# A change to a kernel

A Trainium2 kernel in Tile. Each change is traced through the code before it is run; then its result is given, and at the end why.

## The inputs

From the reference program:

~~~python
D_MODEL = 1024
BATCH = 1
SEQ = 512
DEPTH = 1
N_META = 16
GDN_HEADS = 8
GDN_DK = 128
GDN_DV = 128
CONV_WIDTH = 4
CHUNK = 64
ATT_HEADS = 8
ATT_KV_HEADS = 2
ATT_HD = 128
ATT_GROUP = ATT_HEADS // ATT_KV_HEADS
IDX_HEADS = 8
IDX_HD = 64
TOPK_MAX = 256
Q_BLOCK = 128
ROPE_THETA = 10000.0
D_FF = 4 * D_MODEL
EPS = 1e-6
GDN_QK_W = GDN_HEADS * GDN_DK
GDN_V_W = GDN_HEADS * GDN_DV
ATT_Q_W = ATT_HEADS * ATT_HD
ATT_KV_W = ATT_KV_HEADS * ATT_HD
SPLITS = (GDN_QK_W, GDN_QK_W, GDN_V_W, GDN_V_W, GDN_HEADS, GDN_HEADS,
          ATT_Q_W, ATT_KV_W, ATT_KV_W, IDX_HEADS * IDX_HD, IDX_HD, IDX_HEADS,
          D_MODEL, D_MODEL)
N_IN = sum(SPLITS)
kernel_name = "hybrid_gdn_dsa_gated_block"
_drawn_inputs = setup_inputs
def setup_inputs(seed: int = 0) -> dict:
    key = jax.random.key(seed)
    ks = jax.random.split(key, 20)
    f32 = jnp.float32
    def nrm(k, shape, scale):
        return jax.random.normal(k, shape, f32) * scale
    def gain(k, shape):
        return 1.0 + 0.02 * jax.random.normal(k, shape, f32)
    dt = jnp.exp(jax.random.uniform(ks[5], (DEPTH, GDN_HEADS), f32, math.log(1e-3), math.log(1e-1)))
    return {
        "x": jax.random.normal(ks[0], (BATCH, SEQ, D_MODEL), f32),
        "meta_tokens": nrm(ks[1], (N_META, D_MODEL), 1.0),
        "pre_mix_norm": gain(ks[2], (DEPTH, D_MODEL)),
        "w_in": nrm(ks[3], (DEPTH, D_MODEL, N_IN), D_MODEL ** -0.5),
        "conv_w": nrm(ks[4], (DEPTH, CONV_WIDTH, 2 * GDN_QK_W + GDN_V_W), CONV_WIDTH ** -0.5),
        "a_log": jnp.log(jax.random.uniform(ks[6], (DEPTH, GDN_HEADS), f32, 1.0, 16.0)),
        "dt_bias": jnp.log(jnp.expm1(dt)),
        "gdn_norm": gain(ks[7], (DEPTH, GDN_DV)),
        "w_branch_gdn": nrm(ks[8], (DEPTH, GDN_V_W, D_MODEL), GDN_V_W ** -0.5),
        "w_branch_dsa": nrm(ks[9], (DEPTH, ATT_Q_W, D_MODEL), ATT_Q_W ** -0.5),
        "w_out": nrm(ks[10], (DEPTH, D_MODEL, D_MODEL), D_MODEL ** -0.5),
        "post_mix_norm": gain(ks[11], (DEPTH, D_MODEL)),
        "pre_mlp_norm": gain(ks[12], (DEPTH, D_MODEL)),
        "w_up": nrm(ks[13], (DEPTH, D_MODEL, D_FF), D_MODEL ** -0.5),
        "w_down": nrm(ks[14], (DEPTH, D_FF, D_MODEL), D_FF ** -0.5),
        "post_mlp_norm": gain(ks[15], (DEPTH, D_MODEL)),
    }
def setup_inputs(seed=0):
    import zlib
    import numpy as np
    out = dict(_drawn_inputs(seed))
    spreads = {}
    factors = {'gdn_norm': 3.797, 'post_mix_norm': 3.79, 'pre_mlp_norm': 13.824, 'post_mlp_norm': 17.705}
    for name, (base, spread) in spreads.items():
        noise = np.random.default_rng([zlib.crc32(name.encode()), seed]).standard_normal(out[name].shape)
        drawn = base * np.exp(spread * noise) if base else spread * noise
        out[name] = __import__('jax').numpy.asarray(drawn.astype(out[name].dtype))
    for name, factor in factors.items():
        out[name] = (out[name] * factor).astype(out[name].dtype)
    return out
~~~

## The kernel

This version passes the check below. Parts that the changes do not touch are left out, as marked.

~~~python
import math
from contextlib import ExitStack
import numpy as np
import concourse.bass as bass
import concourse.tile as tile
from concourse import mybir
from concourse._compat import with_exitstack
F32 = mybir.dt.float32
F32R = mybir.dt.float32r
I32 = mybir.dt.int32
AF = mybir.ActivationFunctionType
ALU = mybir.AluOpType
AX = mybir.AxisListType
PSUM = bass.MemoryType.PSUM
DRAM = bass.MemoryType.DRAM
P = 128
D = 1024
KT = D // P
NM = 16
L = 512
T = NM + L
HT = T // 2
NH = 8
NT = L // P
DFF = 4096
EPS = 1e-6
BIG = 1e30
TOPK = 128
IDX_H = 8
IDX_D = 64
S4 = {"a": 4 * T, "b": 4 * L}
@with_exitstack
def hybrid_block(ctx: ExitStack, tc: tile.TileContext, io: dict):
    nc = tc.nc
    V, S, G, TE = nc.vector, nc.scalar, nc.gpsimd, nc.tensor
    def pool(name, bufs=1, stack=ctx, **kw):
        return stack.enter_context(tc.tile_pool(name=name, bufs=bufs, **kw))
    def f(ap):
        return ap.bitcast(F32)
    cst = pool("cst")
    wp = pool("wp")
    wk = pool("wk")
    pp = pool("pp", bufs=3, space=PSUM)
# ... lines 44 to 46 left out
    slots = pool("slots", stack=gctx)
    nctx = ExitStack()
    npool = pool("npool", stack=nctx, side="right")
    def ptile(name, p=None):
        return (p or pp).tile([P, 512], F32, tag="ps", name=name)
    def stile(name):
        return ptile(name, sp)
    def const(name, shape, dt=F32, tag=None):
        return cst.tile(shape, dt, tag=tag or name, name=name)
    ident = const("ident", [P, P])
    G.memset(ident, 0.0)
    G.affine_select(ident, ident, pattern=[[-1, P]], compare_op=ALU.not_equal, fill=1.0, base=0, channel_multiplier=1)
    tri1 = wk.tile([P, 2, P], F32, tag="tb", name="tri1", bufs=2)
# ... lines 60 to 73 left out
    def wload(src, n, name, room=None):
        raw = wp.tile([P, 1024], F32, tag="raw", name=f"raw_{name}", bufs=2)
        nc.sync.dma_start(raw[:, :n], src)
        if room is None:
            room = [wp.tile([P, 1024], F32R, tag="hl", name=f"{x}_{name}", bufs=5) for x in ("hi", "lo")]
        hi, lo = room
        S.copy(hi[:, :n], raw[:, :n])
        V.tensor_tensor(lo[:, :n], raw[:, :n], f(hi[:, :n]), ALU.subtract)
        return hi, lo
    def rsqrt(out, a, shape, tag):
        p, n = shape
        y, t, h = (wk.tile([P, 40], F32, tag=f"rs_{x}", name=f"{x}_{tag}")[:p, :n] for x in "yth")
# ... lines 86 to 95 left out
    def negabs(out, a):
        V.tensor_scalar(out.bitcast(I32), a.bitcast(I32), -(2**31), None, ALU.bitwise_or)
    def tokcols(t):
        return (0, NM) if t == 0 else (NM + (t - 1) * P, P)
    nhi = npool.tile([P, KT, T], F32R, name="nhi")
    nlo = npool.tile([P, KT, T], F32R, name="nlo")
    rb = const("rb", [P, T])
    sqs = wk.tile([P, T], F32, tag="ca", name="sqs", bufs=2)
    xr = slots.tile([P, KT, T], F32, tag="s1", name="xr")
    sq = [slots.tile([P, 4096], F32, tag=("s5", "s6")[x], name=f"sq{x}")[:, : 4 * T].rearrange("p (k t) -> p k t", t=T) for x in range(2)]
# ... lines 106 to 117 left out
    def token_scales():
# ... lines 119 to 128 left out
        def rows():
            pb, pc = stile("pb"), stile("pc")
            for t in range(5):
                c, n = tokcols(t)
                dg = wk.tile([P, P], F32, tag="cb", name=f"dg{t}", bufs=2)
                V.tensor_scalar(dg[:n, :n], ident[:n, :n], rn[:n, t : t + 1], None, ALU.mult)
                if t:
                    TE.matmul(pb[:, c - NM : c - NM + n], ones, dg, start=True, stop=True)
                else:
                    TE.matmul(pc[:, :n], ones[:n, :], dg[:n, :n], start=True, stop=True)
            S.copy(rb[:, :NM], pc[:, :NM])
            S.copy(rb[:, NM:], pb)
        return rn, rows
    marks, todo = [], []
    def later(keep=0, part=None):
        while len(todo) > keep:
            if part is None:
                todo.pop(0)()
            else:
                with tc.issue_after(marks[part].ins):
                    todo.pop(0)()
# ... lines 150 to 180 left out
    def small(name, n=5):
        return const(name, [P, n, NH])
# ... lines 183 to 212 left out
    egc, egl, kts = small("egc"), small("egl"), small("kts")
# ... lines 214 to 220 left out
    gts = wk.tile([32, P + NM], F32, tag="cb", name="gts", bufs=2)
    V.tensor_copy(gts[:, 0:P], gtp[:32, 0:P])
    V.tensor_copy(gts[:NH, P : P + NM], gtp[:NH, P : P + NM])
    gcd = dr.tile([32, P], F32, name="gcd")
    gcdm = dr.tile([NH, NM], F32, name="gcdm")
    G.dma_start(gcd, gts[:, 0:P])
    G.dma_start(gcdm, gts[:NH, P : P + NM])
    E = slots.tile([P, 32, P], F32, tag="s2", name="E")
    for h in range(NH):
        G.dma_start(E[:, 4 * h : 4 * h + 4, :], gcd.rearrange("(o j h) c -> h o j c", o=1, h=NH)[h].broadcast_to([P, NT, P]))
    zsp = cst.tile([P, 1024], F32, tag="st", name="zsp", bufs=2)[:NM]
# ... lines 232 to 235 left out
    def decay_abs(h):
        e = E[:, 4 * h : 4 * h + 4, :]
        V.tensor_tensor(e, e, gc[:, 1:5, h : h + 1].to_broadcast([P, NT, P]), ALU.subtract)
        negabs(e, e)
    silu = []
    def conv(g, c0, parts_of, out, name, wide=False):
        if wide:
            both = wk.tile([P, 2, T], F32, tag="tb", name=f"cb_{name}", bufs=2)
            cv, y = both[:, 0, :], both[:, 1, : T - c0]
        else:
            cv = wk.tile([P, T], F32, tag="cv", name=f"cv_{name}", bufs=2)
            y = wk.tile([P, T], F32, tag="y", name=f"cy_{name}", bufs=2)[:, : T - c0]
# ... lines 248 to 258 left out
    kT = slots.tile([P, NH, T], F32, tag="s1", name="kT")
# ... lines 260 to 263 left out
    LD = 4 * (32 * P + 32)
    ld = [dr.tile([16, LD], F32, name=f"ld{x}") for x in range(2)]
    lam = slots.tile([P, 4096], F32, tag="s6", name="lam")
    lhs = slots.tile([P, 32, P], F32, tag="s3", name="lhs")
    lt = lam[:, 0:1024].rearrange("p (r s) -> p r s", s=32)
    XL = lam[:, 1024:3072].rearrange("p (i c) -> p i c", c=64)
    L1 = lam[:, 3072:4096].rearrange("p (i c) -> p i c", c=32)
    def keys(h):
        w = wload(io["w_k"][h], 1024, f"k{h}")
        parts = proj_a(w, f"k{h}")
        later(1, 0)
        sq = conv(8 + h, 0, parts, kT[:, h, :], f"k{h}", wide=h % 4 > 1)
        S.activation(sq, kT[:, h, :], AF.Square)
        todo.append(lambda: key_norms(h, sq))
    def key_norms(h, sq):
        ps = stile(f"kss{h}")
        for t in range(5):
            c, n = tokcols(t)
            TE.matmul(ps[:n, t : t + 1], sq[:, c : c + n], one, start=True, stop=True)
        x = h // 4
        S.copy(ssk[:, x, 1:5, h % 4], ps[:, 1:5])
        S.copy(ssk[:NM, x, 0, h % 4 : h % 4 + 1], ps[:NM, 0:1])
    def products(x):
        nonlocal last_exp
        h0 = 4 * x
# ... lines 289 to 310 left out
        with tc.issue_after(rd.ins):
            for q in range(2):
                r1, r2 = slice(64 * q, 64 * q + 32), slice(64 * q + 32, 64 * q + 64)
                G.tensor_copy(L1[r2, ii, :], lhs[r2, ii, r1])
            G.tensor_copy(XL[64:128, ii, :], lhs[64:128, ii, 0:64])
# ... lines 316 to 321 left out
    def products_lead():
        gpm = stile("gpm")
        for h in range(NH):
            TE.matmul(gpm[:NM, h * NM : (h + 1) * NM], kT[:, h, 0:NM], kT[:, h, 0:NM], start=True, stop=True)
        for h in range(NH):
            V.scalar_tensor_tensor(Lmm[:, h, :], gpm[:NM, h * NM : (h + 1) * NM], a1[:NM, 0, h : h + 1], Em[:, h, :], ALU.mult, ALU.mult)
    xd = dr.tile([32, 4, 32, 32], F32, name="xd")
    yd = dr.tile([32, 4, 32, 32], F32, name="yd")
    lm_ = dr.tile([NH, NM, NM], F32, name="lm_")
    ym_ = dr.tile([NH, NM, NM], F32, name="ym_")
    def substitute(nlane, n, lt, x, tmp):
        G.memset(x, 0.0)
        G.memset(x.rearrange("p a b -> p (a b)")[:, 0 : n * n : n + 1], 1.0)
        for s in range(n - 1):
            a, b = n - 1 - s, s + 1
            tv = tmp[:, : a * b].rearrange("p (a b) -> p a b", b=b)
            V.tensor_tensor(tv, lt[:, s + 1 :, s : s + 1].to_broadcast([nlane, a, b]), x[:, s : s + 1, :b].to_broadcast([nlane, a, b]), ALU.mult)
            V.tensor_tensor(x[:, s + 1 :, :b], x[:, s + 1 :, :b], tv, ALU.subtract)
            yield
        V.tensor_copy(tmp.rearrange("p (a b) -> p a b", b=n), x.rearrange("p a b -> p b a"))
    Ym = const("Ym", [NM, NH, NM])
    Y = [slots.tile([P, S4[x]], F32, tag=f"s4{x}", name=f"Y{x}")[:, :2048].rearrange("p (i c) -> p i c", c=P) for x in "ab"]
    def inverse():
        lx, ltmp = (wk.tile([P, 1024], F32, tag="tb", name=f"sub{x}", bufs=2) for x in range(2))
# ... lines 346 to 348 left out
        G.memset(XL[0:32, :, 32:64], 0.0)
        yield from substitute(P, 32, lt, xl, ltmp)
        G.dma_start(yd.rearrange("i b r s -> (i b) (r s)"), ltmp)
        G.dma_start(xd.rearrange("i b r s -> (i b) (r s)"), lx)
        for b in (2, 0, 1, 3):
            r = slice(32 * b, 32 * b + 32)
            for x in range(2):
                G.dma_start(Y[x][r, :, r], yd[16 * x : 16 * x + 16, b].rearrange("i s c -> s i c"))
            if b < 3:
                G.dma_start((XL[r, :, r] if b < 2 else L1[r]), xd[:, b].rearrange("i r s -> r i s"))
        yield
        zl, zx = (zsp[:NH, o : o + 256].rearrange("p (a b) -> p a b", b=NM) for o in (0, 256))
        G.dma_start(zl, lm_)
        zt = zsp[:NH, 512:768]
        yield from substitute(NH, NM, zl, zx, zt)
        G.dma_start(ym_.rearrange("h s c -> h (s c)"), zt)
        G.dma_start(Ym, ym_.rearrange("h s c -> s h c"))
    inv = inverse()
    def advance(n):
        for _ in range(n):
            next(inv, None)
    vb = slots.tile([P, 32, P], F32, tag="s5", name="vb")
    vbm = cst.tile([NM, NH, P], F32, tag="st", name="vbm", bufs=2)
    for h in range(NH):
# ... lines 373 to 376 left out
        if h == 1:
            products(1)
            products_lead()
            G.dma_start(lm_.rearrange("h r s -> r h s"), Lmm)
            G.affine_select(E, E, pattern=[[0, 32], [1, P]], compare_op=ALU.is_ge, fill=0.0, base=0, channel_multiplier=-1)
        advance(3 if h > 3 else 0)
        def value_rows(h=h, vT=vT):
            ps, pm = stile(f"vtp{h}"), stile(f"vtm{h}")
            for j in range(NT):
                TE.transpose(ps[:, j * P : (j + 1) * P], vT[:, NM + j * P : NM + (j + 1) * P], ident)
            TE.transpose(pm[:NM, 0:P], vT[:, 0:NM], ident)
            for j in range(NT):
                S.mul(vb[:, 4 * h + j, :], ps[:, j * P : (j + 1) * P], a2[:, 1 + j, h : h + 1])
            S.mul(vbm[:, h, :], pm[:NM, 0:P], a2[:NM, 0, h : h + 1])
        todo.append(value_rows)
    qT = slots.tile([P, NH, L], F32, tag="s3", name="qT")
    ssq = const("ssq", [P, NT, NH])
    for h in range(NH):
# ... lines 395 to 400 left out
        def scores(h=h, q=q, sq=sq):
            ps = stile(f"qss{h}")
            for j in range(NT):
                TE.matmul(ps[:, j : j + 1], sq[:, j * P : (j + 1) * P], one, start=True, stop=True)
            S.copy(ssq[:, :, h], ps[:, 0:NT])
            pa = stile(f"qk{h}")
            for j in range(NT):
                c = j * P
                TE.matmul(pa[:, c : c + P], kT[:, h, NM + c : NM + c + P], q[:, c : c + P], start=True, stop=True)
            e = E[:, 4 * h : 4 * h + 4, :]
            V.tensor_tensor(e, pa.rearrange("p (j c) -> p j c", c=P), e, ALU.mult)
# ... lines 412 to 420 left out
    def rows_part(pt, pairs, lhs, t, cs, first=True, last=True):
        for i, (c, (hi, lo)) in enumerate(pairs):
            for kk in range(2):
                lh, ll = lhs(2 * c + kk, t)
                whi, wlo = (a.rearrange("p (k d) -> p k d", k=2)[:, kk, cs] for a in (hi, lo))
                beg, end = first and i + kk == 0, last and i == len(pairs) - 1 and kk == 1
                TE.matmul(pt, lh, whi, start=beg, stop=False)
                TE.matmul(pt, lh, wlo, start=False, stop=False)
                TE.matmul(pt, ll, whi, start=False, stop=end)
    def proj_half(src, name, lhs, evac, chunks=4, room=lambda: None, order=range(NT)):
        pts = [stile(f"{name}{t}") for t in range(4)]
        for c in range(chunks):
            w = wload(src[c], 1024, f"{name}{c}", room())
            for t in order:
                rows_part(pts[t], [(c, w)], lhs, t, slice(0, 512), c == 0, c == chunks - 1)
        for t in order:
            evac(pts[t], t)
    def proj_rows(src, name, lhs, evac, done, more, room):
        proj_half(src[0], f"{name}a", lhs, lambda pt, t: evac(pt, t, 0, 512, 0))
        ws = [(c, wload(src[1, c], 1024, f"{name}b{c}", room[c])) for c in range(4)]
        for t in range(NT):
            pt = ptile(f"{name}b{t}")
            rows_part(pt, ws, lhs, t, slice(0, 512))
            evac(pt, t, 512, 512, 1)
            done(t, 2)
            if t:
                more(t - 1)
        more(NT - 1)
    gnh = const("gnh", [P, P])
    G.dma_start(gnh, io["gdn_norm"].broadcast_to([P, P]))
    zn = slots.tile([P, NT, D], F32, tag="s6", name="zn")
    def z_products():
        for hf in range(4):
            ws = [wload(io["w_z"][hf, c], 1024, f"z{hf}{c}") for c in range(2)]
            for t in range(NT):
                pt = ptile(f"pb_z{hf}{t}")[:, :256]
                ts = slice(NM + t * P, NM + (t + 1) * P)
                for k in range(KT):
                    whi, wlo = (a[:, (k % 4) * 256 : (k % 4) * 256 + 256] for a in ws[k // 4])
# ... lines 460 to 462 left out
                    if k % (KT // 2) == KT // 2 - 1 and k < KT - 1:
                        yield mm
                zg = wk.tile([P, T], F32, tag=("y", "cv")[t % 2], name=f"zg{hf}{t}", bufs=2)[:, :256]
                S.activation(zg, pt, AF.Silu, scale=rn[:, 1 + t : 2 + t])
                V.tensor_tensor(
                    zn[:, t, hf * 256 : hf * 256 + 256].rearrange("p (a b) -> p a b", b=P), zg.rearrange("p (a b) -> p a b", b=P),
                    gnh.rearrange("p (o b) -> p o b", o=1).to_broadcast([P, 2, P]), ALU.mult,
                )
                yield mm
    zgen = z_products()
    filled = None
    def fill(n):
        nonlocal filled
        for _ in range(n):
            filled = next(zgen, filled)
    def behind():
        return tc.issue_after(filled.ins) if filled is not None else ExitStack()
    fill(5)
    Mt = wk.tile([P, 1024], F32, tag="tb", name="Mt", bufs=2)
    for half in range(2):
        pm, py = stile(f"pm{half}"), stile(f"py{half}")
        with behind():
            for q in range(2):
                r1, r2 = slice(64 * q, 64 * q + 32), slice(64 * q + 32, 64 * q + 64)
                for i in range(16):
                    e = half * 16 + i
                    TE.matmul(pm[r1, 32 * i : 32 * i + 32], L1[r2, e, :], Y[half][r2, i, r2], start=True, stop=True)
        fill(1)
        for q in range(2):
            r1 = slice(64 * q, 64 * q + 32)
            S.copy(Mt[r1, half * 512 : half * 512 + 512], pm[r1, :])
        with behind():
            for q in range(2):
                r1 = slice(64 * q, 64 * q + 32)
                for i in range(16):
                    e = half * 16 + i
                    TE.matmul(py[r1, 32 * i : 32 * i + 32], (L1 if q else XL)[r1, e, 0:32], Mt[r1, 32 * e : 32 * e + 32], start=True, stop=True)
        fill(1)
        for q in range(2):
            r1, r2 = slice(64 * q, 64 * q + 32), slice(64 * q + 32, 64 * q + 64)
            S.mul(Y[half][r1, :, r2], py[r1, :].rearrange("p (a b) -> p a b", b=32), -1.0)
        V.transpose(XL[32:64, half * 16 : half * 16 + 16, 0:32], Y[half][0:32, :, 32:64])
    for qd in range(4):
        pm, py = stile(f"pm2{qd}"), stile(f"py2{qd}")
        M2 = wk.tile([64, 512], F32, tag="tb", name=f"M2{qd}", bufs=2)
        with behind():
            for i in range(8):
                e = qd * 8 + i
                TE.matmul(pm[:64, 64 * i : 64 * i + 64], XL[64:128, e, :], Y[e // 16][64:128, e % 16, 64:128], start=True, stop=True)
        S.copy(M2[:, :512], pm[:64, :])
        fill(1 if qd < 3 else 0)
        with behind():
            for i in range(8):
                e = qd * 8 + i
                TE.matmul(py[:64, 64 * i : 64 * i + 64], XL[0:64, e, :], M2[:, 64 * i : 64 * i + 64], start=True, stop=True)
        S.mul(Y[qd // 2][0:64, qd % 2 * 8 : qd % 2 * 8 + 8, 64:128], py[:64, :].rearrange("p (a b) -> p a b", b=64), -1.0)
    fill(99)
    def ktok(cols, n, col, h0, name):
        ps = stile(f"ktp{name}")
        for i in range(4):
            TE.transpose(ps[:n, i * P : (i + 1) * P], kT[:, h0 + i, cols], ident)
        kt = wk.tile([P, 512], F32, tag="cc", name=f"kt{name}", bufs=2)[:n].rearrange("p (a b) -> p a b", b=P)
        V.tensor_tensor(kt, ps[:n].rearrange("p (a b) -> p a b", b=P), kts[:n, col, h0 : h0 + 4].rearrange("p (a o) -> p a o", o=1).to_broadcast([n, 4, P]), ALU.mult)
        return kt
    def hs(i):
        return slice(i * P, (i + 1) * P)
    def recurrence():
        st = cst.tile([P, NH, P], F32, tag="st", name="st_m", bufs=2)
        grp = (0, 4)
        kt = [ktok(slice(0, NM), NM, 0, h0, f"m{h0}") for h0 in grp]
        for a, h0 in enumerate(grp):
            pw, pu = stile(f"pwm{h0}"), stile(f"pum{h0}")
            for i in range(4):
                TE.matmul(pw[:NM, hs(i)], Ym[:, h0 + i, :], vbm[:, h0 + i, :], start=True, stop=True)
            wsb = wk.tile([P, 512], F32, tag="cb", name=f"wm{h0}", bufs=2)[:NM]
            S.copy(wsb, pw[:NM, :])
            for i in range(4):
                TE.matmul(pu[:, hs(i)], kt[a][:, i, :], wsb[:, hs(i)], start=True, stop=True)
            S.copy(st[:, h0 : h0 + 4, :].rearrange("p a b -> p (a b)"), pu)
        for j in range(NT):
            last = j == NT - 1
            c = slice(NM + j * P, NM + (j + 1) * P)
            st2 = None if last else cst.tile([P, NH, P], F32, tag="st", name=f"st_{j}", bufs=2)
            sso = wk.tile([P, NH], F32, tag="sso", name=f"sso{j}", bufs=2)
            osb = wk.tile([P, NH, P], F32, tag="tb", name=f"osb{j}", bufs=2)
            pk, R, pw, wsb, kt = {}, {}, {}, {}, {}
            for h0 in grp:
                pk[h0] = stile(f"pk{j}{h0}")
                for i in range(4):
                    TE.matmul(pk[h0][:, hs(i)], kT[:, h0 + i, c], st[:, h0 + i, :], start=True, stop=True)
            for h0 in grp:
                R[h0] = wk.tile([P, 512], F32, tag="ca", name=f"R{j}{h0}", bufs=2)
                for i in range(4):
                    h = h0 + i
                    V.scalar_tensor_tensor(R[h0][:, hs(i)], pk[h0][:, hs(i)], a3[:, 1 + j, h : h + 1], vb[:, 4 * h + j, :], ALU.mult, ALU.add)
            for h0 in grp:
                pw[h0] = stile(f"pw{j}{h0}")
                for i in range(4):
                    TE.matmul(pw[h0][:, hs(i)], Y[h0 // 4][:, 4 * i + j, :], R[h0][:, hs(i)], start=True, stop=True)
                wsb[h0] = wk.tile([P, 512], F32, tag="cb", name=f"w{j}{h0}", bufs=2)
                S.copy(wsb[h0], pw[h0])
            for h0 in grp:
                pq = stile(f"pq{j}{h0}")
                for i in range(4):
                    TE.matmul(pq[:, hs(i)], qT[:, h0 + i, j * P : (j + 1) * P], st[:, h0 + i, :], start=True, stop=True)
                for i in range(4):
                    S.mul(osb[:, h0 + i, :], pq[:, hs(i)], egc[:, 1 + j, h0 + i : h0 + i + 1])
            if not last:
                kt = [ktok(c, P, 1 + j, h0, f"{j}{h0}") for h0 in grp]
                for a, h0 in enumerate(grp):
                    pu = stile(f"pu{j}{h0}")
                    for i in range(4):
                        TE.matmul(pu[:, hs(i)], kt[a][:, i, :], wsb[h0][:, hs(i)], start=True, stop=True)
                    for i in range(4):
                        h = h0 + i
                        V.scalar_tensor_tensor(st2[:, h, :], st[:, h, :], egl[:, 1 + j, h : h + 1], pu[:, hs(i)], ALU.mult, ALU.add)
            for h0 in grp:
                po = stile(f"po{j}{h0}")
                for i in range(4):
                    TE.matmul(po[:, hs(i)], E[:, 4 * (h0 + i) + j, :], wsb[h0][:, hs(i)], start=True, stop=True)
                o = osb[:, h0 : h0 + 4, :].rearrange("p a b -> p (a b)")
                V.tensor_tensor(o, po, o, ALU.add)
                sq = R[h0]
                S.activation(sq, o, AF.Square)
                V.tensor_reduce(sso[:, h0 : h0 + 4], sq.rearrange("p (a b) -> p a b", b=P), AX.X, ALU.add)
            st = st2
            V.tensor_tensor(sso, sso, rqq[:, j, :], ALU.mult)
            V.tensor_scalar(sso, sso, EPS, None, ALU.add)
            ro = wk.tile([P, NH], F32, tag="ro", name=f"ro{j}", bufs=2)
            rsqrt(ro, sso, (P, 8), f"o{j}")
            V.tensor_tensor(ro, ro, rq[:, j, :], ALU.mult)
            for h in range(NH):
                z = zn[:, j, hs(h)]
                V.scalar_tensor_tensor(z, osb[:, h, :], ro[:, h : h + 1], z, ALU.mult, ALU.mult)
    with tc.high_priority(offset=600):
        recurrence()
    def split(hi, lo, src):
        S.copy(hi, src)
        V.tensor_tensor(lo, src, f(hi), ALU.subtract)
    def rope_tables(name):
        tb = wk.tile([P, 2, T], F32, tag="tb", name=f"tb_{name}", bufs=2)
        nc.sync.dma_start(tb, io[name])
        for i in range(2):
            V.tensor_tensor(tb[:, i, :], tb[:, i, :], rb, ALU.mult)
        return tb
    def rope(parts, tb, half, base, out, name, np_=P):
        for pt, c, n in parts:
            u = wk.tile([P, T], F32, tag="y", name=f"ru_{name}{c}", bufs=2)
            b = base + c
            for s in range(0, np_, half):
                d = s ^ half
                S.copy(u[d : d + half, :n], pt[s : s + half, :n])
            V.tensor_tensor(u[:np_, :n], u[:np_, :n], tb[:np_, 1, b : b + n], ALU.mult)
            o = out[:np_, c : c + n]
            V.tensor_tensor(o, pt[:np_, :n], tb[:np_, 0, b : b + n], ALU.mult)
            V.tensor_tensor(o, o, u[:np_, :n], ALU.add)
    tbi = rope_tables("rope_i")
    ik = cst.tile([P, 2, T], F32R, tag="st", name="ik", bufs=2)
    ikr = wk.tile([P, T], F32, tag="cv", name="ikr", bufs=2)
    rope([(misc, 0, T)], tbi, 32, 0, ikr, "ik", np_=64)
    for o in (0, 64):
        S.copy(ik[o : o + 64, 0, :], ikr[:64, :])
    for o in (0, 64):
        V.tensor_tensor(ik[o : o + 64, 1, :], ikr[:64, :], f(ik[0:64, 0, :]), ALU.subtract)
    iq = slots.tile([P, 8, L], F32R, tag="s1", name="iq")
    def index_queries(m):
        w = wload(io["w_iq"][m], 1024, f"iq{m}")
        r = wk.tile([P, T], F32, tag="cv", name=f"iqr{m}", bufs=2)[:, :L]
        rope(proj_a(w, f"iq{m}", full=False), tbi, 32, NM, r, f"iq{m}")
        for x in range(2):
            a, b = slice(64 * x, 64 * x + 64), slice(64 - 64 * x, 128 - 64 * x)
            S.copy(iq[a, 2 * m + x, :], r[a])
            V.tensor_tensor(iq[b, 2 * m + x, :], r[a], f(iq[a, 2 * m + x, :]), ALU.subtract)
    wi = small("wi", NT)
# ... lines 637 to 639 left out
    ak = slots.tile([P, S4["a"]], F32R, tag="s4a", name="ak").rearrange("p (x g t) -> p x g t", x=2, g=2)
    mask = slots.tile([P, S4["b"]], F32, tag="s4b", name="mask")[:, : sum(nks)]
    def index_scores(i):
# ... lines 643 to 645 left out
        for h in range(IDX_H):
            qs = slice(i * P, (i + 1) * P)
            r = wk.tile([P, T], F32, tag="ca", name=f"ir{i}{h}", bufs=2)[:, :nk]
            for o, n in parts:
                ps = stile(f"is{i}{h}{o}")
                TE.matmul(ps[:, :n], iq[:, h, qs], ik[:, 0, o : o + n], start=True, stop=False)
                TE.matmul(ps[:, :n], iq[:, h, qs], ik[:, 1, o : o + n], start=False, stop=True)
# ... lines 653 to 657 left out
        tail = acc[:, nk - P : nk]
        G.affine_select(tail, tail, pattern=[[-1, P]], compare_op=ALU.is_ge, fill=-BIG, base=0, channel_multiplier=1)
    def gate(wname, m, out):
        w = wload(io[wname][m], 1024, f"{wname}{m}")
        ((pt, _, _),) = proj_a(w, f"{wname}{m}", full=False)
        V.tensor_tensor(out, pt, rb[:, NM:], ALU.mult)
        S.activation(out, out, AF.Tanh, scale=0.5)
    yhi = slots.tile([P, NH, L], F32R, tag="s3", name="yhi")
    ylo = slots.tile([P, NH, L], F32R, tag="s2", name="ylo")
    mg = slots.tile([P, KT, L], F32, tag="s5", name="mg")
    def gdn_rows():
        for h in range(NH):
            ps = stile(f"yt{h}")
            for j in range(NT):
                TE.transpose(ps[:, j * P : (j + 1) * P], zn[:, j, h * P : (h + 1) * P], ident)
            split(yhi[:, h, :], ylo[:, h, :], ps)
    def gate_a(m):
        gate("w_ga", m, mg[:, m, :])
    def branch_a(m):
        w = wload(io["w_bg"][m], 1024, f"bg{m}")
        ((pt, _, _),) = proj_a(w, f"bg{m}", moving=(yhi, ylo, 0), full=False)
        V.scalar_tensor_tensor(mg[:, m, :], mg[:, m, :], 1.0, pt, ALU.add, ALU.mult)
# ... lines 680 to 683 left out
    av = [cst.tile([P, 5, 256], F32R, tag="st", name=f"av{x}", bufs=2) for x in range(2)]
    V.memset(misc, 0.0)
    S.copy(av[0][0:96, 4, :], misc[:, 0:256])
    for g in range(2):
        w = wload(io["w_ak"][g], 1024, f"ak{g}")
        r = wk.tile([P, T], F32, tag="cv", name=f"akr{g}", bufs=2)
        rope(proj_a(w, f"ak{g}"), tba, 64, 0, r, f"ak{g}")
        split(ak[:, 0, g, :], ak[:, 1, g, :], r)
    for g in range(2):
        w = wload(io["w_av"][g], 1024, f"av{g}")
        vT = wk.tile([P, T], F32, tag="cv", name=f"avT{g}", bufs=2)
        for pt, c, n in proj_a(w, f"av{g}"):
            V.tensor_tensor(vT[:, c : c + n], pt[:, :n], rb[:, c : c + n], ALU.mult)
        ps, pm = stile(f"avp{g}"), stile(f"avm{g}")
        for t in range(4):
            TE.transpose(ps[:, t * P : (t + 1) * P], vT[:, NM + t * P : NM + (t + 1) * P], ident)
        TE.transpose(pm[:NM, 0:P], vT[:, 0:NM], ident)
        gs = slice(g * P, (g + 1) * P)
        split(av[0][:, 0:4, gs], av[1][:, 0:4, gs], ps.rearrange("p (a b) -> p a b", b=P))
        S.copy(av[0][0:NM, 4, gs], pm[:NM, 0:P])
        S.copy(av[0][32 : 32 + NM, 4, gs], pm[:NM, 0:P])
        V.tensor_tensor(av[0][64 : 64 + NM, 4, gs], pm[:NM, 0:P], f(av[0][0:NM, 4, gs]), ALU.subtract)
    aq = []
    def queries(g, r_):
        if r_ == 0:
            aq.append(slots.tile([P, 2, 4, L], F32R, tag=("s6", "s3")[g], name=f"aq{g}"))
        w = wload(io["w_aq"][4 * g + r_], 1024, f"aq{g}{r_}")
        query_done(g, r_, proj_a(w, f"aq{g}{r_}", full=False))
    def query_done(g, r_, parts):
        a = aq[g]
        r = wk.tile([P, T], F32, tag="cv", name=f"aqr{g}{r_}", bufs=2)[:, :L]
        rope(parts, tba, 64, NM, r, f"aq{g}{r_}")
        split(a[:, 0, r_, :], a[:, 1, r_, :], r)
    for r_ in range(4):
        queries(0, r_)
    for i in range(NT):
        nk = nks[i]
        mk = mask[:, offs[i] : offs[i] + nk]
        m8 = wk.tile([P, 8], F32, tag="m8", name=f"m8{i}", bufs=2)
        if i == 0:
            rev = wk.tile([P, 512], F32, tag="cc", name="rev", bufs=2)[:, :nk]
# ... lines 725 to 737 left out
    lms = slots.tile([P, 2, 4, T], F32, tag="s1", name="lms")
    scale = float(P) ** -0.5
    pm3 = [wk.tile([P, 512], F32R, tag="cc", name=f"pm3{x}", bufs=2)[0:96, :] for x in range(2)]
    for x in range(2):
        S.copy(pm3[x], misc[:, 0:512])
    sgb = slots.tile([P, KT, L], F32, tag="s2", name="sgb")
    aq.append(slots.tile([P, 2, 4, L], F32R, tag="s3", name="aq1"))
# ... lines 745 to 764 left out
    def dense_piece():
        nonlocal passed
        passed = next(dense, passed)
    def after_piece():
        return tc.issue_after(passed.ins) if passed is not None else ExitStack()
    def softmax(g, i):
# ... lines 771 to 775 left out
        mx = wk.tile([P, 3, 4], F32, tag="mx", name=f"mx{i}{g}", bufs=2)
# ... lines 777 to 792 left out
        nm, sm, rs = (wk.tile([P, 4], F32, tag=x, name=f"{x}{i}{g}", bufs=2) for x in ("nm", "sm", "rs"))
# ... lines 794 to 800 left out
    def weigh(g, po, t, ph, pl):
        gs = slice(g * P, (g + 1) * P)
        if pl is None:
            TE.matmul(po, av[0][0:96, 4, gs], ph, start=False, stop=True)
        else:
            TE.matmul(po, av[0][:, t, gs], ph, start=(t == 0), stop=False)
            TE.matmul(po, av[0][:, t, gs], pl, start=False, stop=False)
            TE.matmul(po, av[1][:, t, gs], ph, start=False, stop=False)
    def values(g, i, lm):
# ... lines 810 to 812 left out
        held = []
        for t in range(i + 2):
# ... lines 815 to 828 left out
            else:
                ph = wk.tile([P, 512], F32R, tag="ca", name=f"ph{i}{g}{t}", bufs=2)
                pl = wk.tile([P, 512], F32R, tag="cb", name=f"pl{i}{g}{t}", bufs=2)
# ... lines 832 to 837 left out
    for _ in range(2):
# ... lines 839 to 847 left out
    for _ in dense:
# ... lines 849 to 852 left out
    mhi = slots.tile([P, KT, L], F32R, tag="s1", name="mhi")
    mlo_ = [slots.tile([P, S4[x]], F32R, tag=f"s4{x}", name=f"mlo{x}")[:, :2048].rearrange("p (k t) -> p k t", t=L) for x in "ab"]
    mlo = [mlo_[k // 4][:, k % 4, :] for k in range(KT)]
    for m in range(KT):
# ... lines 857 to 865 left out
        tm = wk.tile([P, T], F32, tag="y", name=f"tm{m}", bufs=2)[:, :L]
# ... lines 867 to 869 left out
    h2 = slots.tile([P, NT, D], F32, tag="s3", name="h2")
    gx = slots.tile([P, 4, D], F32, tag="s5", name="gx")
# ... lines 872 to 877 left out
    xs = slots.tile([P, NT, D], F32, tag="s6", name="xs")
# ... lines 879 to 881 left out
    def rms(out, a, t, sc_, name):
        v = wk.tile([P, 1], F32, tag="rv", name=f"rv_{name}", bufs=2)
        if a.shape[-1] > 1:
            V.reduce_sum(v, a, axis=AX.X)
            a = v
        V.tensor_scalar(v, a, sc_, EPS, ALU.mult, ALU.add)
        rsqrt(out, v, (P, 1), name)
    def mix_done(t, n):
        r1 = wk.tile([P, 1], F32, tag="r1", name=f"r1{t}", bufs=2)
        rms(r1, ss2[:, t, :n], t, 0.25 / D, f"mix{t}")
        V.tensor_scalar(r1, r1, 0.5, None, ALU.mult)
        for b in range(2):
            x = slice(512 * b, 512 * b + 512)
            V.scalar_tensor_tensor(h2[:, t, x], h2[:, t, x], r1, xs[:, t, x], ALU.mult, ALU.add)
    bop = {x: mp.tile([P, 2, 4, 256], F32R, name=f"bop{x}") for x in ("B11", "B21", "B22", "T1")}
    F = [cst.tile([P, 1024], F32, tag="st", name=f"F0{x}", bufs=2) for x in range(2)] + [wk.tile([P, 1024], F32, tag="tb", name=f"F1{x}", bufs=2) for x in range(2)]
    def fblock(b, t):
        return F[2 * b + t // 2][:, 512 * (t % 2) : 512 * (t % 2) + 512].rearrange("p (k t) -> p k t", t=P)
    def operand(x, t_, src):
        nonlocal last_n2
        if x == "B12" and x not in bop:
            t = slots.tile([P, 2, 2, 4, 256], F32R, tag="s1", name="b12t2")
            bop["B12"] = bop["T3"] = t[:, 0]
            bop["T2"] = t[:, 1]
        o = bop[x][:, :, :, t_ % 2 * P : t_ % 2 * P + P]
        S.copy(o[:, 0], src)
        last_n2 = V.tensor_tensor(o[:, 1], src, f(o[:, 0]), ALU.subtract)
    def mix_more(t):
        for b in range(2):
            ps = stile(f"n2t{t}{b}")
            for k in range(4):
                kk = 4 * b + k
                TE.transpose(ps[:, k * P : (k + 1) * P], h2[:, t, kk * P : (kk + 1) * P], ident)
            gm = gmT[:, 4 * b : 4 * b + 4].rearrange("p (k o) -> p k o", o=1).to_broadcast([P, 4, P])
            V.tensor_tensor(fblock(b, t), ps.rearrange("p (k t) -> p k t", t=P), gm, ALU.mult)
            operand(f"B{b + 1}{t // 2 + 1}", t, fblock(b, t))
    def token_sums():
# ... lines 919 to 928 left out
        t4 = [cst.tile([P, 1024], F32R, tag="st", name=f"t4{x}", bufs=2) for x in range(2)]
# ... lines 930 to 934 left out
    def mlp_scale():
        sm = wk.tile([P, NT], F32, tag="s1", name="s1n", bufs=2)
        for t in range(NT):
            S.activation(gx[:, 1, :], h2[:, t, :], AF.Square, accum_out=sm[:, t : t + 1])
        V.tensor_scalar(sm, sm, 1.0 / D, EPS, ALU.mult, ALU.add)
        rsqrt(rmlp, sm, (P, NT), "n2")
        V.tensor_tensor(rmlp, rmlp, rmlp, ALU.mult)
        V.scalar_tensor_tensor(rmd, rmlp, 1.0 / D, rmlp, ALU.mult, ALU.mult)
    def o_evac(pt, t, c0, n, i):
        cs = slice(c0, c0 + n)
        V.tensor_tensor(h2[:, t, cs], pt, gpost[:, cs], ALU.mult)
        jk = wk.tile([P, T], F32, tag="ca", name=f"jk{i}{t}", bufs=2)[:, :n]
        S.activation(jk, pt, AF.Square, accum_out=ss2[:, t, i : i + 1])
    def quarters_of(t):
        return [t[:, i, :] for i in range(4)]
    room = quarters_of(slots.tile([P, 4, 1024], F32R, tag="s2", name="oroom"))
    proj_rows(io["w_out"], "o", lambda k, t: (mhi[:, k, t * P : (t + 1) * P], mlo[k][:, t * P : (t + 1) * P]), o_evac, mix_done, mix_more,
              (room[0:2], room[2:4], None, None))
    gfin = [wk.tile([P, 512], F32, tag="cc", name=f"gfin{x}", bufs=2) for x in range(2)]
    for x in range(2):
        G.dma_start(gfin[x], io["post_mlp_norm"][:, 512 * x : 512 * x + 512].broadcast_to([P, 512]))
    acc_ = [slots.tile([P, S4[x]], F32, tag=f"s4{x}", name=f"macc{x}")[:, :2048].rearrange("p (t d) -> p t d", d=D) for x in "ab"]
    acc = [acc_[t // 2][:, t % 2, :] for t in range(NT)]
    ss3 = const("ss3", [P, NT, 4])
    NG = DFF // 512
# ... lines 960 to 962 left out
    def pair(name):
        nonlocal turn
        turn += 1
        x = turn % (4 if "pair" in side else 3)
        if x == 3:
            return side["pair"]
        hi = wp.tile([P, 1024], F32R, tag="hl", name=f"hi_{name}", bufs=5)
        return [hi, side["lo"] if x == 2 and "lo" in side else wp.tile([P, 1024], F32R, tag="hl", name=f"lo_{name}", bufs=5)]
    def up_block(i, k, g):
        return io["w_up"][4 * g + 2 * i : 4 * g + 2 * i + 2, :, 512 * k : 512 * k + 512].rearrange("m p c -> p m c")
    def load(raw, i, k, g):
        nc.sync.dma_start(raw.rearrange("p (m c) -> p m c", m=2), up_block(i, k, g))
    def parts(raw, room):
        split(room[0], room[1], raw)
        return room
    def product(pt, w, b, start):
        b = [x.rearrange("p (k t) -> p k t", t=256) for x in b] if isinstance(b, list) else [b[:, 0], b[:, 1]]
        for m in range(2):
            o = pt[:, 256 * m : 256 * m + 256]
            for k in range(4):
                ws = slice(512 * m + k * P, 512 * m + k * P + P)
                for i, (x, y) in enumerate(((0, 0), (0, 1), (1, 0))):
                    TE.matmul(o, w[x][:, ws], b[y][:, k, :], start=start and m + k + i == 0, stop=m == 1 and k == 3 and i == 2, skip_group_check=True)
    def copied(pt, tag, name):
        t = wk.tile([P, T], F32, tag=tag, name=name, bufs=2)[:, :L]
        S.copy(t, pt)
        return t
    def hidden(g, i, j, a, b=None):
        u = wk.tile([P, T], F32, tag="y", name=f"u{g}{i}{j}", bufs=2)[:, :L]
        if b is None:
            S.activation(u, a, AF.Relu)
            V.tensor_tensor(u, u, u, ALU.mult)
        else:
            V.tensor_tensor(u, a, b, ALU.add)
            V.scalar_tensor_tensor(u, u, 0.0, u, ALU.max, ALU.mult)
        o = us[g][:, :, 2 * i : 2 * i + 2, 256 * j : 256 * j + 256]
        split(o[:, 0], o[:, 1], u.rearrange("p (a t) -> p a t", t=256))
    def up_plain(g):
        early = quarters_of(slots.tile([P, 4, 1024], F32R, tag="s2", name="eroom"))
        ws = [wload(io["w_up"][4 * g + m], 1024, f"up{g}{m}", (early[0:2], early[2:4], None, None)[m]) for m in range(4)]
        us[g] = slots.tile([P, 2, 4, L], F32R, tag="s6", name=f"u{g}")
# ... lines 1004 to 1015 left out
    def up(g):
        nm = f"up{g}"
        if g == 1:
            R = {"21": gx[:, 2, :], "22": gx[:, 3, :]}
            for x in ("11", "12"):
                R[x] = wp.tile([P, 1024], F32, tag="raw", name=f"raw_{nm}{x}", bufs=2)
        else:
            R = {x: side["R"][:, i, :] for i, x in enumerate(("11", "12", "21", "22"))}
        if "S" not in side:
            side["S"] = wk.tile([P, 1024], F32, tag="tb", name="Ssum", bufs=2)
            side["lo"] = wk.tile([P, 1024], F32R, tag="tb", name="lo_side", bufs=2)
# ... lines 1027 to 1029 left out
        X = ptile(f"{nm}X")
        product(X, parts(R["11"], pair(f"{nm}A11")), bop["B11"], True)
        E1 = copied(X, "cb", f"E1{g}")
        us[g] = slots.tile([P, 2, 4, L], F32R, tag="s2", name=f"u{g}")
        V.tensor_tensor(s_, R["21"], R["22"], ALU.add)
        Y = ptile(f"{nm}Y")
# ... lines 1036 to 1039 left out
        U = copied(X, "cv", f"U{g}")
# ... lines 1041 to 1046 left out
        Z = ptile(f"{nm}Z")
# ... lines 1048 to 1051 left out
    def lhs(gs):
        def get(k, t):
            return tuple(us[gs[k // 4]][:, x, k % 4, t * P : (t + 1) * P] for x in range(2))
        return get
    def down(gs):
        g = gs[-1]
        def evac(pt, t, hf):
            a = acc[t][:, 512 * hf : 512 * hf + 512]
            if gs[0] == 0:
                S.copy(a, pt)
            else:
                V.tensor_tensor(a, a, pt, ALU.add)
        for hf in range(2):
            c0 = 2 * (gs[0] % 2)
            n = 2 * len(gs)
            proj_half(io["w_down"][g // 2][hf][c0 : c0 + n], f"d{g}{hf}", lhs(gs), lambda pt, t: evac(pt, t, hf), n, lambda: pair("d"), (2, 3, 0, 1))
    def down_last(g):
        def d_evac(pt, t, c0, n, i, end):
            a = acc[t][:, c0 : c0 + n]
            V.tensor_tensor(a, a, pt, ALU.add)
            jk = wk.tile([P, T], F32, tag="ca", name=f"jd{i}{t}", bufs=2)[:, :n]
            if end:
                V.tensor_tensor_reduce(out=jk, in0=a, in1=a, scale=1.0, scalar=0.0, op0=ALU.mult, op1=ALU.add, accum_out=ss3[:, t, i : i + 1])
            else:
                S.activation(jk, a, AF.Square, accum_out=ss3[:, t, i : i + 1])
            G.tensor_tensor(a, a, gfin[c0 // 512][:, c0 % 512 : c0 % 512 + n], ALU.mult)
        def out(t, n):
            r3 = wk.tile([P, 1], F32, tag="r1", name=f"r3{t}", bufs=2)
            rms(r3, ss3[:, t, :n], t, rmd[:, t : t + 1], f"fin{t}")
            V.tensor_tensor(r3, r3, rmlp[:, t : t + 1], ALU.mult)
            for x in (slice(0, 512), slice(512, 1024)) if n == 2 else (slice(0, 512), slice(512, 768), slice(768, 1024)):
                o = acc[t][:, x]
                V.scalar_tensor_tensor(o, o, r3, h2[:, t, x], ALU.mult, ALU.add)
                nc.sync.dma_start(io["out"][t * P : (t + 1) * P, x], o)
# ... lines 1086 to 1102 left out
    side["pair"] = quarters_of(slots.tile([P, 4, 1024], F32R, tag="s5", name="side_pair"))[0:2]
    turn = 3
    side["R"] = slots.tile([P, 4, 1024], F32, tag="s6", name="R")
# ... lines 1106 to 1113 left out
def layout(x, meta_tokens, pre_mix_norm, w_in, conv_w, a_log, dt_bias, gdn_norm, w_branch_gdn, w_branch_dsa, w_out,
           post_mix_norm, pre_mlp_norm, w_up, w_down, post_mlp_norm):
    def cols(w, c0, n, width=P):
        k = w.shape[0] // P
        a = np.asarray(w)[:, c0 : c0 + n * width].reshape(k, P, n, width)
        return a.transpose(2, 1, 0, 3).reshape(n, P, k * width)
# ... lines 1120 to 1130 left out
    def quarters(w):
        a = np.asarray(w).reshape(2, 4, P, 4, 256)
        return a.transpose(3, 0, 2, 1, 4).reshape(4, 2, P, 1024)
    def rows(w):
        a = np.asarray(w).reshape(-1, 4, 2, P, 2, 512)
        return a.transpose(0, 4, 1, 3, 2, 5).reshape(-1, 2, 4, P, 1024)
    def table(dim):
        e = (-(np.arange(0, dim, 2, dtype=np.float32)) / np.float32(dim)).astype(np.float64)
        inv = (10000.0**e).astype(np.float32)
        ang = np.arange(T, dtype=np.float32)[None, :] * inv[:, None]
        c, s = np.cos(ang), np.sin(ang)
        r = P // dim
        return np.stack([np.tile(np.concatenate([c, c]), (r, 1)), np.tile(np.concatenate([-s, s]), (r, 1))], axis=1).astype(np.float32)
# ... lines 1144 to 1153 left out
OUT = "out"
def kernel(**inputs):
    import concourse.bacc as bacc
    from concourse.bass_utils import run_bass_kernel_spmd
    arrays = layout(**inputs)
    nc = bacc.Bacc("TRN2", target_bir_lowering=False, num_devices=1)
    io = {k: nc.dram_tensor(k, a.shape, mybir.dt.from_np(a.dtype), kind="ExternalInput").ap() for k, a in arrays.items()}
    io[OUT] = nc.dram_tensor(OUT, (L, D), F32, kind="ExternalOutput").ap()
    with tile.TileContext(nc) as tc:
        hybrid_block(tc, io)
    r = run_bass_kernel_spmd(nc, [arrays], core_ids=[0])
    return r.results[0][OUT].reshape(1, L, D)
~~~

## The check

Each version is built for the chip and then run in the instruction-level simulator with its race detector on. The run must end, and the outputs must be finite and agree with the reference within bounds. A version can fail by a data race, a semaphore race, a deadlock, NaN or inf, wrong values, a read of memory that it has not written, or a refusal by the build. The simulator fills memory that was never written with NaN and refuses most reads of bytes that still belong to an earlier tile. Tile gives a tile its slot at its first write; tiles of one tag take their slots in the order in which the code first writes them, while other ready work may be reordered; a deadlock over slots is found when the kernel is built.

## Change 1, to the kernel above

~~~diff
--- before.py
+++ after.py
@@ -477,6 +477,34 @@
             filled = next(zgen, filled)
     def behind():
         return tc.issue_after(filled.ins) if filled is not None else ExitStack()
+    def ktok(cols, n, col, h0, name):
+        ps = stile(f"ktp{name}")
+        for i in range(4):
+            TE.transpose(ps[:n, i * P : (i + 1) * P], kT[:, h0 + i, cols], ident)
+        kt = wk.tile([P, 512], F32, tag="cc", name=f"kt{name}", bufs=2)[:n].rearrange("p (a b) -> p a b", b=P)
+        V.tensor_tensor(kt, ps[:n].rearrange("p (a b) -> p a b", b=P), kts[:n, col, h0 : h0 + 4].rearrange("p (a o) -> p a o", o=1).to_broadcast([n, 4, P]), ALU.mult)
+        return kt
+    def hs(i):
+        return slice(i * P, (i + 1) * P)
+    def lead_state():
+        st = cst.tile([P, NH, P], F32, tag="st", name="st_m", bufs=2)
+        yield
+        for h0 in (0, 4):
+            with behind():
+                kt = ktok(slice(0, NM), NM, 0, h0, f"m{h0}")
+            yield
+            pw, pu = stile(f"pwm{h0}"), stile(f"pum{h0}")
+            with behind():
+                for i in range(4):
+                    TE.matmul(pw[:NM, hs(i)], Ym[:, h0 + i, :], vbm[:, h0 + i, :], start=True, stop=True)
+            wsb = wk.tile([P, 512], F32, tag="cb", name=f"wm{h0}", bufs=2)[:NM]
+            S.copy(wsb, pw[:NM, :])
+            yield
+            with behind():
+                for i in range(4):
+                    TE.matmul(pu[:, hs(i)], kt[:, i, :], wsb[:, hs(i)], start=True, stop=True)
+            S.copy(st[:, h0 : h0 + 4, :].rearrange("p a b -> p (a b)"), pu)
+            yield st
     fill(5)
     Mt = wk.tile([P, 1024], F32, tag="tb", name="Mt", bufs=2)
     for half in range(2):
@@ -502,6 +530,8 @@
             r1, r2 = slice(64 * q, 64 * q + 32), slice(64 * q + 32, 64 * q + 64)
             S.mul(Y[half][r1, :, r2], py[r1, :].rearrange("p (a b) -> p a b", b=32), -1.0)
         V.transpose(XL[32:64, half * 16 : half * 16 + 16, 0:32], Y[half][0:32, :, 32:64])
+    lead = lead_state()
+    next(lead)
     for qd in range(4):
         pm, py = stile(f"pm2{qd}"), stile(f"py2{qd}")
         M2 = wk.tile([64, 512], F32, tag="tb", name=f"M2{qd}", bufs=2)
@@ -516,29 +546,16 @@
                 e = qd * 8 + i
                 TE.matmul(py[:64, 64 * i : 64 * i + 64], XL[0:64, e, :], M2[:, 64 * i : 64 * i + 64], start=True, stop=True)
         S.mul(Y[qd // 2][0:64, qd % 2 * 8 : qd % 2 * 8 + 8, 64:128], py[:64, :].rearrange("p (a b) -> p a b", b=64), -1.0)
+        fill(1)
+        next(lead)
+    fill(1)
+    next(lead)
+    fill(1)
+    lead_st = next(lead)
     fill(99)
-    def ktok(cols, n, col, h0, name):
-        ps = stile(f"ktp{name}")
-        for i in range(4):
-            TE.transpose(ps[:n, i * P : (i + 1) * P], kT[:, h0 + i, cols], ident)
-        kt = wk.tile([P, 512], F32, tag="cc", name=f"kt{name}", bufs=2)[:n].rearrange("p (a b) -> p a b", b=P)
-        V.tensor_tensor(kt, ps[:n].rearrange("p (a b) -> p a b", b=P), kts[:n, col, h0 : h0 + 4].rearrange("p (a o) -> p a o", o=1).to_broadcast([n, 4, P]), ALU.mult)
-        return kt
-    def hs(i):
-        return slice(i * P, (i + 1) * P)
     def recurrence():
-        st = cst.tile([P, NH, P], F32, tag="st", name="st_m", bufs=2)
+        st = lead_st
         grp = (0, 4)
-        kt = [ktok(slice(0, NM), NM, 0, h0, f"m{h0}") for h0 in grp]
-        for a, h0 in enumerate(grp):
-            pw, pu = stile(f"pwm{h0}"), stile(f"pum{h0}")
-            for i in range(4):
-                TE.matmul(pw[:NM, hs(i)], Ym[:, h0 + i, :], vbm[:, h0 + i, :], start=True, stop=True)
-            wsb = wk.tile([P, 512], F32, tag="cb", name=f"wm{h0}", bufs=2)[:NM]
-            S.copy(wsb, pw[:NM, :])
-            for i in range(4):
-                TE.matmul(pu[:, hs(i)], kt[a][:, i, :], wsb[:, hs(i)], start=True, stop=True)
-            S.copy(st[:, h0 : h0 + 4, :].rearrange("p a b -> p (a b)"), pu)
         for j in range(NT):
             last = j == NT - 1
             c = slice(NM + j * P, NM + (j + 1) * P)
~~~

### Trace

1. The diff, hunk by hunk.
 - Hunk 1 moves `ktok` and `hs` up and adds generator `lead_state`. It touches `st_m` (tag "st"), `kt` (tag "cc"), `wm` (tag "cb"), `ktp`/`pw`/`pu` from `stile` (pool `sp`), and reads `kT`, `ident`, `kts`, `Ym`, `vbm`. Its TensorE work is under `behind()`.
 - Hunk 2 creates `lead` after the `half` loop and steps it once.
 - Hunk 3 adds `fill(1); next(lead)` at the end of every `qd` trip, then two more fills and steps, and binds `lead_st`. The old definitions and the meta-token block of `recurrence` go; `st = lead_st`.

2. Generator count. `lead_state` yields once after the tile call, then three times per `h0`: after `ktok`, after the `wsb` copy, and at `yield st`. That is 1 + 3 + 3 = 7. The calls are 1 before the loop, 4 in it, 1, and 1 for `lead_st`, which is 7. The seventh is the second `yield st`, so `lead_st` is the tile with both halves written. This closes.

3. Operands and writers. `Ym` is written by the end of `inverse()`; is it complete in code order? No `advance` stands in the printed lines from `fill(5)` to the old place of `recurrence`, so moving the read within that stretch passes no printed `advance`. `vbm` is written by `value_rows` closures run earlier; parts of that loop are left out. `kT` keeps "s1" until `iq`, written much later. Shapes: `Ym[:, h, :]` is 16×16 and `vbm[:, h, :]` is 16×128, giving `pw[:16, 128 cols]`; `kt[:, i, :]` is 16×128 and `wsb[:16]` 16×128, giving 128×128. Same as the removed lines. Closed.

4. Tag "st", two slots: `zsp`, `vbm`, `st_m`, `st_0`. `st_m` takes the slot of `zsp`, whose last access is in `inverse`. `st_0` comes after both `pw` groups have read `vbm`. No cycle. "cc" has `ktm0`, `ktm4`; "cb" has `wm0`, `wm4`; both have two buffers and short lives. PSUM tiles from `sp`: in trip order `pm, py, ktp`, then `pm, py, pw`, then `pm, py, pu`, then `pm, py, ktp`. Each is read by one evacuation that precedes the next need; `pu` gets its slot at its first write, not at its `tile()` call. Closed.

5. The fills. `z_products` yields twice per unit (one `hf`, one `t`): once at `k` = 3, from `if k % (KT // 2) == KT // 2 - 1 and k < KT - 1`, and once after the evacuation. There are 16 units and 32 yields. The matmul lines inside are left out, but `mm` is used as `.ins` and the loop fills `pt`. Yield 2n is the end of unit n; yield 2n−1 is its middle, after matmuls into its `pt`.

6. Where does a unit's evacuation go? `S.activation(zg, pt, ...)` writes `zg`, and `V.tensor_tensor(zn[:, t, ...], zg, ...)` writes `zn`. `zn` is `slots.tile(..., tag="s6")`. `lam` is also `slots.tile(..., tag="s6")`, and `slots` has the default `bufs=1`. `XL` and `L1` are views of `lam`. So the first write of `zn` must wait for the last access of `lam`: the matmul `py[:64, ...]` with `XL[0:64, e, :]` in trip `qd` = 3. None of the units can write `zn` before that.

7. How many units can be taken up meanwhile? Each `zg` uses tag "y" or "cv" by `t % 2`, two buffers each: units 1 and 3 hold "y", units 2 and 4 hold "cv". Each stays held, because its reader is the blocked `zn` write. So activations 1 to 4 can run and free their `pt`. Activation 5 needs a "y" buffer and cannot run; activation 6 needs "cv", likewise; 7 needs "y". The `pt` tiles come from `ptile`, pool `pp`, `bufs=3`. Units 5, 6 and 7 can therefore fill the three banks and hold them. Unit 8 cannot write its first matmul until `lam` is released. The safe limit is yield 14, the end of unit 7.

8. Count for the version before. `fill(5)` gives 5; the two `half` trips add 2 each, giving 9; `qd` = 0, 1, 2 add one each, giving 12; `qd` = 3 adds `fill(0)`. The last `XL` matmuls are behind yield 12, the end of unit 6. Its last matmul needs only six units' `pt`, within the limit of seven. This agrees with that version passing.

9. Count after the change.
 - Before `qd` = 0: 9.
 - `qd` = 0: 10 in the middle, 11 at the end.
 - `qd` = 1: 12, then 13.
 - `qd` = 2: 14 in the middle; its `py` group is behind 14, still possible. The end `fill(1)` makes 15.
 - `next(lead)` of that trip places the `pu` matmuls behind 15.
 - `qd` = 3: `with behind():` puts the `pm` matmuls behind yield 15, and with `fill(0)` the `py` matmuls too.
 Yield 15 is the middle of unit 8 (`hf` = 1, `t` = 3), a matmul into unit 8's `pt`.

10. Is there a way out? `issue_after` adds an edge from each TensorE instruction in the block to `filled.ins`, so the `qd` = 3 matmuls cannot be ordered ahead of unit 8's matmul. The chain is: unit 8's `pt` waits for a `pp` bank; the bank of unit 5 waits for activation 5; activation 5 waits for a "y" buffer; that buffer waits for the `zn` write of unit 1; this waits for the "s6" slot; the slot waits for `lam`'s last reads in `qd` = 3; those wait, through `behind()`, for unit 8's matmul. The chain closes on itself. Reordering other ready work frees none of these. Older holders of "y", "cv" or `pp` could only reduce the room. Weights are no escape either: "hl" buffers do not free any of the items in the chain.

11. Remaining places. `high_priority` now covers only the chunk loop; the lead state runs at ordinary priority, which changes order but not data. `kt` inside `behind()` includes a VectorE multiply, to which the edge does not apply, since it takes only instructions on the engine of `filled.ins`. The `S.copy` of `pu` writes all of `st_m`'s eight heads over the two groups. Nothing wrong here.

12. Forecast. The single fault is the cycle of step 10. It comes from fixed counts (4 `zg` buffers, 3 `pp` banks, 15 yields) and not from timing, so it holds on every schedule. It involves slots, so the build should find the deadlock before any value is computed.

Verdict before the run: it deadlocks (chance of passing: 4 in 100).

### Result

The version deadlocked.

~~~text
DeadlockException: Deadlock detected!
Tile zn_2509 (needed by I-2549, InstTensorTensor from kernel.py::467) is waiting for a slot of tag 's6' of pool 'slots' (bufs=1); all of that tag's slots are held by lam_339.
Tile raw_z30_3150 (needed by I-3151, InstDMACopy from kernel.py::76) is waiting for a slot of tag 'raw' of pool 'wp' (bufs=2); all of that tag's slots are held by raw_z20_3013, raw_z21_3019.
Tile lo_z20_3016 (needed by I-3018, InstTensorTensor from kernel.py::81) is waiting for a slot of tag 'hl' of pool 'wp' (bufs=5); all of that tag's slots are held by hi_z10_2776, hi_z11_2782, hi_z20_3015, lo_z10_2777, lo_z11_2783.
Tile zg10_2827 (needed by I-2828, InstActivation from kernel.py::466) is waiting for a slot of tag 'y' of pool 'wk' (bufs=2); all of that tag's slots are held by zg00_2547, zg02_2638.
Tile zg11_2883 (needed by I-2884, InstActivation from kernel.py::466) is waiting for a slot of tag 'cv' of pool 'wk' (bufs=2); all of that tag's slots are held by zg01_2575, zg03_2737.
Tile pb_z13_2952 (needed by I-2953, InstMatmult from kernel.py::460) is waiting for a slot of tag 'ps' of pool 'pp' (bufs=3); all of that tag's slots are held by pb_z10_2786, pb_z11_2839, pb_z12_2895.
If the tiles on a line above must be live at the same time, raise bufs= for their tag or give some of them another tag.
  line 1179, in kernel: with tile.TileContext(nc) as tc:
~~~

## Trying a fix

Steps 9 and 10 found this: `pb_z13` is unit 8, the matmul of yield 15; `pp` is full with units 5 to 7, `zg10` waits on "y", and `zn` waits on `lam`. The set-off is the end `fill(1)` of trip `qd` = 2, beyond the limit of 14.

~~~diff
--- before.py
+++ after.py
@@ -547,5 +547,5 @@
                 TE.matmul(py[:64, 64 * i : 64 * i + 64], XL[0:64, e, :], M2[:, 64 * i : 64 * i + 64], start=True, stop=True)
         S.mul(Y[qd // 2][0:64, qd % 2 * 8 : qd % 2 * 8 + 8, 64:128], py[:64, :].rearrange("p (a b) -> p a b", b=64), -1.0)
-        fill(1)
+        fill(0 if qd == 2 else 1)
         next(lead)
     fill(1)
~~~

Trip 2 now ends at yield 14, so both matmul groups of trip 3 wait only for unit 7, which fits the third `pp` bank. `lam` is then released before yield 15 is asked for. The seven steps of `lead` are unchanged. The margin is zero yields, and a slot conflict in left-out lines, such as the size of pool `sp`, could still show; both look unlikely. Chance of passing: 85 in 100.

The patched version passed the check.

The run confirms that stopping at yield 14 ends the deadlock; the patched version was not run on a chip. The patch cures the fault for the check, since the last `XL` matmuls no longer depend on unit 8. It gives up one gate fill, between the `py` group and the lead step of `qd` = 2. By the count, dropping the end fill of trip 0 or 1 instead would also leave 14.

## Why change 1 failed

Work that must release a slot may be tied by `issue_after` only to a generator step that can run before that slot is free. Here the limit of 14 yields follows from the one "s6" slot of `slots`, two buffers each for "y" and "cv", and three `pp` banks.

Before the change, the last `XL` matmuls stood behind yield 12, two yields inside the limit.

On a chip. The build stops while the instructions are being ordered, so no program exists and nothing reaches a chip.

The trace in hindsight. Steps 6 to 10 decided it and hold: the limit of seven units, set against yield 15.

The waits on "raw" and "hl", which step 10 only brushed, belong to weight loads for later units, stuck behind the same stop.

Step 5 took the first matmul into each `pt` to lie in the left-out part of `z_products`; the message bears this out, since an `InstMatmult` needs `pb_z13_2952`. Step 3 leaned on left-out lines for `vbm`; the patched version reads it in the same stretch and passed. The run showed no second fault.

To carry over. When more generator steps are put ahead of work tied by `issue_after` to the newest step, count how many units can run before the slot that this work must release is free, using every tag's `bufs`, and compare that with the yield reached at the last tied group that still uses that slot.
